# A change to a kernel

A Trainium2 kernel in raw Bass. Each change is traced through the code before it is run; then its result is given, and at the end why.

## The inputs

From the reference program:

~~~python
D_MODEL = 1024
BATCH = 1
SEQ = 256
DEPTH = 1
N_MIXERS = 3
N_LAYERS_A = len(range(0, DEPTH, N_MIXERS))
N_LAYERS_B = len(range(1, DEPTH, N_MIXERS))
N_LAYERS_C = len(range(2, DEPTH, N_MIXERS))
DEEPNORM_ALPHA = (2.0 * DEPTH) ** 0.25
DEEPNORM_BETA = (8.0 * DEPTH) ** -0.25
LN_EPS = 1e-5
A_HEADS = 8
A_HEAD_DIM = D_MODEL // A_HEADS
MOBA_BLOCK = 256
MOBA_TOPK = 3
MOBA_Q_CHUNK = 16
REL_BUCKETS = 32
REL_MAX_DIST = 128
B_GROUPS = 8
B_WIDTH = 2 * D_MODEL
B_CHUNK = 128
C_HEADS = 4
C_KEY_DIM = D_MODEL // 2
C_VAL_DIM = D_MODEL
C_DK = C_KEY_DIM // C_HEADS
C_DV = C_VAL_DIM // C_HEADS
C_GATE_RANK = 16
C_GATE_NORMALIZER = 16.0
C_CHUNK = 64
C_IN_WIDTH = 2 * C_KEY_DIM + 2 * C_VAL_DIM + C_GATE_RANK
N_EXPERTS = 32
TOP_K = 4
D_EXPERT = D_MODEL
SWIGLU_LIMIT = 7.0
SWIGLU_ALPHA = 1.702
MOE_ROW_BLOCK = 128
MIX_WIDTH = D_MODEL
HGRN_WIDTH = MIX_WIDTH // 2
HGRN_HEADS = 4
HGRN_HEAD_DIM = HGRN_WIDTH // HGRN_HEADS
CONV_WIDTH = MIX_WIDTH - HGRN_WIDTH
CONV_K = 3
def setup_inputs(seed=0):
    out = dict(first_inputs(seed))
    for name, value in second_inputs(seed + 1).items():
        if name != "x":
            out[name + "_2"] = value
    return out
def setup_inputs(seed=0):
    import zlib
    import numpy as np
    out = dict(_drawn_inputs(seed))
    spreads = {}
    factors = {'moe_b_gate_up': 8.0, 'moe_b_down': 7.851, 'hgrn_norm_g_2': 2.713}
    for name, (base, spread) in spreads.items():
        noise = np.random.default_rng([zlib.crc32(name.encode()), seed]).standard_normal(out[name].shape)
        drawn = base * np.exp(spread * noise) if base else spread * noise
        out[name] = __import__('jax').numpy.asarray(drawn.astype(out[name].dtype))
    for name, factor in factors.items():
        out[name] = (out[name] * factor).astype(out[name].dtype)
    return out
~~~

## The kernel

This version passes the check below. Parts that the changes do not touch are left out, as marked.

~~~python
from contextlib import ExitStack
import numpy as np
import concourse.bass as bass
from concourse import mybir
P = 128
T, D = 256, 1024
NT = T // P
KC = D // P
H = 8
N_EXP, TOPK, FE = 32, 4, 1024
CAP = 64
ITEMS = N_EXP + (T * TOPK - N_EXP) // CAP + 1
ICOLS = ITEMS + 1
HG = 4
CB = 4
FF = 2816
FB = FF // P
UPG = FB // 2
LEVELS = (1, 2, 4, 8, 16, 32, 64)
ALPHA = 2.0 ** 0.25
LN_EPS, RMS_EPS = 1e-5, 1e-6
# ... lines 22 to 25 left out
SLOTS = 8
# ... lines 27 to 67 left out
def build(nc, x, rel_bias, a_w_in, a_w_out, ln_g, ln_b, w_router, b_router, w_gu, b_gu, w_down, b_down,
# ... lines 69 to 72 left out
    with ExitStack() as ctx:
        def sb(name, shape, dt=f32):
            return ctx.enter_context(nc.sbuf_tensor(name, shape, dt))
        def sem(name):
            return ctx.enter_context(nc.semaphore(name))
        ring = sb("ring", [P, SLOTS * SLOT])
        cst = sb("cst", [P, CONSTS])
        vrow_a = sb("vrow_a", [P, P])
        vrow_b = sb("vrow_b", [36, P])
        vcol = sb("vcol", [P, 164])
        arena = sb("arena", [P, 18640])
        bank = [ctx.enter_context(nc.psum_tensor(f"bank{b}", [P, 512], f32)) for b in range(8)]
# ... lines 85 to 94 left out
        def slot(s, a):
            return ring[:, s * SLOT:(s + 1) * SLOT].rearrange("p (a b) -> p a b", a=a)
        ident, ones = const("ident"), const("ones")
        roots = [(n, 1) for n in range(6)] + [(6, 2 * HG)] + [(n + 7, 1) for n in range(7, 13)]
        variance, inv_root, newton = at(18560, 24), at(18584, 24), at(18608, 24)
        x_tok = at(0, NT, D)
# ... lines 101 to 111 left out
        rel_tab = at(14912, 512, rows=H)
        bucket_sb = at(15424, 512, rows=32)
        behind_sb = at(15936, 512, rows=H)
        relb_sb = at(16448, H, rows=32)
        stats = at(16460, NT, 2, 6)
        moments = at(16484, NT, 2)
        row_g = at(16512, D)
        row_b = at(17536, D)
        h1 = at(4096, NT, D)
# ... lines 121 to 160 left out
        x2 = at(0, NT, D)
# ... lines 162 to 165 left out
        q2 = at(6160, HG, T)
        lf = at(7184, HG, T)
        k2 = at(8208, HG, T)
        cum = at(9232, HG, T)
        cum2 = at(10256, HG, T)
        v2 = at(11280, NT, 512)
        sg2 = at(12304, NT, 512)
        zl = at(13328, HG, T)
        kl = at(14352, HG, T)
        ql = at(15376, HG, T)
# ... lines 176 to 184 left out
        gb = scratch(2560, CB, T)
        o_tok = at(13328, NT, 512)
        mixT = at(4112, HG, T)
        x3 = at(6160, NT, D)
        aT = at(8208, FB, T)
# ... lines 190 to 192 left out
        ss2 = at(16408, 16)
        sq_sum = at(16424, 16)
        y_out = at(2048, NT, D)
        x_in, const_in, rel_in, vrow_in = sem("x_in"), sem("const_in"), sem("rel_in"), sem("vrow_in")
        attn_w = [sem(f"attn_w{s}") for s in range(SLOTS)]
        moe_w = [sem(f"moe_w{s}") for s in range(6)]
        w2_in = [sem(f"w2_in{s}") for s in range(W2_SLOTS)]
# ... lines 200 to 202 left out
        rel_ps, rel_ready = sem("rel_ps"), sem("rel_ready")
        vcol_ps, vcol_ready = sem("vcol_ps"), sem("vcol_ready")
        xT_ps, xT_act, xT_dve = sem("xT_ps"), sem("xT_act"), sem("xT_dve")
        proj_ps, proj_act, proj_dve = sem("proj_ps"), sem("proj_act"), sem("proj_dve")
# ... lines 207 to 209 left out
        out_ps, h1_ready = sem("out_ps"), sem("h1_ready")
# ... lines 211 to 222 left out
        y_ready, prod_ready, moe_done = sem("y_ready"), sem("prod_ready"), sem("moe_done")
        var_ready, rough_ready = sem("var_ready"), sem("rough_ready")
        x2_ready, xn_ready = sem("x2_ready"), sem("xn_ready")
        hT_ps, hT_act, hT_dve = sem("hT_ps"), sem("hT_act"), sem("hT_dve")
        f_abs, lf_ready, lfm_ready, k_ready = sem("f_abs"), sem("lf_ready"), sem("lfm_ready"), sem("k_ready")
        f_log = sem("f_log")
# ... lines 229 to 235 stand in the diff
                                                     sem("x3_ready"))
        x_sq, up_ps, up_ready, up_sig, a_ready = (sem("x_sq"), sem("up_ps"), sem("up_ready"), sem("up_sig"),
                                                  sem("a_ready"))
        cv_ready = sem("cv_ready")
        down_ps, down_sq, y_done, out_done = sem("down_ps"), sem("down_sq"), sem("y_done"), sem("out_done")
        dve_step, act_step = sem("dve_step"), sem("act_step")
# ... lines 242 to 250 left out
        w2_loads = []
# ... lines 252 to 269 left out
        w2_count, seen = [], [0] * W2_SLOTS
# ... lines 271 to 275 left out
        def _(sp):
            sp.dma_start(x_tok, x.rearrange("(t p) d -> p t d", p=P)).then_inc(x_in, 16)
            sp.dma_start(cst[:, :], consts[:, :]).then_inc(const_in, 16)
            for s in range(6):
                sp.dma_start(slot(s, KC), a_w_in[:, s * 512:(s + 1) * 512].rearrange("(c p) n -> p c n", p=P)
                             ).then_inc(attn_w[s], 16)
            for g in range(2):
                sp.dma_start(slot(6 + g, KC), a_w_out[:, g * 512:(g + 1) * 512].rearrange("(c p) n -> p c n", p=P)
                             ).then_inc(attn_w[6 + g], 16)
            def load_expert(e, wait_slot):
                for s in range(6):
                    wait_slot(s)
                    if s < 4:
                        src = w_gu[bass.ds(e, 1), s * 256:(s + 1) * 256, :].rearrange("o (c p) n -> p (o c) n", p=P)
                        dst = slot(s, 2)
                    else:
                        src = w_down[bass.ds(e, 1), (s - 4) * 512:(s - 3) * 512, :].rearrange(
                            "o (c p) n -> p (o c) n", p=P)
# ... lines 294 to 300 stand in the diff
            n_items = sp.value_load(item_exp[0:1, ICOLS:ICOLS + 1], min_val=1, max_val=ITEMS)
            with sp.Fori(1, ITEMS) as i:
                with sp.If(i < n_items):
                    e = sp.value_load(item_exp[0:1, bass.ds(i, 1)], min_val=0, max_val=N_EXP - 1)
                    load_expert(e, lambda s: sp.wait_ge(w_used[s], i))
            def wait_used(n):
# ... lines 307 to 313 stand in the diff
            for n, (s, parts) in enumerate(w2_loads):
                if n == 0:
                    continue
                if n >= W2_SLOTS:
                    wait_used(n - W2_SLOTS)
                for dst, src in parts:
                    sp.dma_start(dst, src).then_inc(w2_in[s], 16)
            for t in range(NT):
                sp.wait_ge(y_done, t + 1)
                sp.dma_start(out[t * P:(t + 1) * P, :], y_out[:, t, :]).then_inc(out_done, 16)
            sp.wait_ge(out_done, 16 * NT)
        @block.gpsimd
        def _(pool):
            pool.dma_start(bucket_sb, buckets[:, :]).then_inc(rel_in, 16)
            pool.dma_start(behind_sb, behind[:, :]).then_inc(rel_in, 16)
            pool.dma_start(relb_sb, rel_bias[:, :]).then_inc(rel_in, 16)
            fc = ffn_conv.rearrange("j (f p) -> (j f) p", p=P)
            pool.dma_start(vrow_a[:, :], fc[0:P, :]).then_inc(vrow_in, 16)
            pool.dma_start(vrow_b[0:4, :], fc[P:132, :]).then_inc(vrow_in, 16)
            for start, rows, src in ((4, 8, pre_mix_g), (12, 8, pre_ffn_g)):
                pool.dma_start(vrow_b[start:start + rows, :], src.rearrange("(c p) -> c p", p=P)).then_inc(vrow_in, 16)
            pool.dma_start(vrow_b[20:32, :], conv_w.rearrange("j (c p) -> (j c) p", p=P)).then_inc(vrow_in, 16)
            pool.dma_start(vrow_b[32:36, :], hgrn_g.rearrange("(c p) -> c p", p=P)).then_inc(vrow_in, 16)
            pool.dma_start(row_g, row(ln_g[0, :], D)).then_inc(ln0_in, 16)
            pool.dma_start(row_b, row(ln_b[0, :], D)).then_inc(ln0_in, 16)
            pool.wait_ge(rel_ready, 1)
            pool.dma_start(rel_rows[:, :], rel_tab).then_inc(rel_stored, 16)
            pool.wait_ge(rel_stored, 16)
            rel_t = rel_rows.tensor
            pool.dma_start(bias[:, :, 0:P], bass.AP(rel_t, P, [[1, P], [2 * T, H], [1, P]])).then_inc(bias_in, 16)
            pool.dma_start(bias[:, :, P:3 * P], bass.AP(rel_t, 0, [[1, P], [2 * T, H], [1, 2 * P]])
                           ).then_inc(bias_in, 16)
            pool.wait_ge(prob_ready, H)
            pool.wait_ge(pt_ps, H)
# ... lines 348 to 350 left out
                pool.dma_start(bgu[q * 32:(q + 1) * 32, :], b_gu[:, q * 512:(q + 1) * 512]).then_inc(moe_small_in, 16)
            pool.dma_start(bdown, b_down[:, :]).then_inc(moe_small_in, 16)
            pool.wait_ge(h1_ready, NT)
            pool.dma_start(row_g, row(ln_g[1, :], D)).then_inc(ln1_in, 16)
            pool.dma_start(row_b, row(ln_b[1, :], D)).then_inc(ln1_in, 16)
            pool.dma_start(lev, levels[:, :, :]).then_inc(lev_in, 16)
# ... lines 357 to 376 stand in the diff
                    b = 2 * t + g
# ... lines 378 to 386 stand in the diff
                g, half = divmod(r, 2)
# ... lines 388 to 397 stand in the diff
                if g < 4:
                    for j in range(2):
                        col = (2 * half + j) * P
                        for c in range(KC):
                            last = mm(bank[b][:, j * T:(j + 1) * T], w[:, c, col:col + P], xT[:, c, :],
                                      start=c == 0, stop=c == KC - 1)
                else:
                    for c in range(KC):
                        last = mm(bank[b][:, :], xT[:, c, half * P:(half + 1) * P], w[:, c, :],
                                  start=c == 0, stop=c == KC - 1)
# ... lines 408 to 416 left out
            def turn_probs(h):
# ... lines 418 to 421 left out
                for j in range(3):
                    last = turn(b[:, j * P:(j + 1) * P], p[:, j * P:(j + 1) * P])
                last.then_inc(pt_ps, 1)
            def values(h):
                pe.wait_ge(pt_ready, h + 1)
                if h >= 2:
                    pe.wait_ge(o_ready, h - 1)
                b, p = bank[4 + h % 2], probT[:, h % 2, :]
                mm(b[:, 0:T], v_tok[:, 0, h * P:(h + 1) * P], p[:, 0:T], start=True, stop=True)
                mm(b[:, P:T], v_tok[:, 1, h * P:(h + 1) * P], p[:, T:3 * P], start=False, stop=True,
                   skip_group_check=True).then_inc(o_ps, 1)
# ... lines 433 to 438 stand in the diff
                turn_probs(h)
                if h + 2 < H:
# ... lines 441 to 449 stand in the diff
                    last.then_inc(out_ps, 1)
            for t in range(NT):
                pe.wait_ge(h1_ready, t + 1)
                for g in range(2):
                    b = 4 + 2 * t + g
                    for j in range(4):
                        last = turn(bank[b][:, j * P:(j + 1) * P], h1[:, t, (4 * g + j) * P:(4 * g + j + 1) * P])
# ... lines 457 to 504 left out
            with pe.Fori(0, ITEMS) as i:
                with pe.If(i < n_items):
# ... lines 507 to 510 left out
                    for q in range(4):
                        half = q % 2
                        mm(bank[q // 2][half * 64:half * 64 + 64, :], bias_sel[:, q, :], bgu, start=True, stop=False)
                    for c in range(KC):
# ... lines 515 to 517 left out
                        for q in range(4):
                            half = q % 2
# ... lines 520 to 536 left out
                    for c in range(KC):
                        if c % 4 == 0:
                            pe.wait_ge(moe_w[4 + c // 4], i * 16 + 16)
                        lhs = actT[:, c % 4, (c // 4) * 64:(c // 4) * 64 + 64]
# ... lines 541 to 553 left out
            pe.drain().then_inc(moe_done, 1)
            def turn_tokens(src, ready, ps):
                for t in range(NT):
                    pe.wait_ge(*ready(t))
                for b in range(4):
                    for j in range(2):
                        for t in range(NT):
                            last = turn(bank[b][:, j * T + t * P:j * T + (t + 1) * P],
                                        src[:, t, (2 * b + j) * P:(2 * b + j + 1) * P])
                    last.then_inc(ps, 1)
            def w2_wait(n):
                pe.wait_ge(w2_in[w2_loads[n][0]], w2_count[n])
                return slot(w2_loads[n][0], KC)
            def channels(w, dst, col):
                for c in range(KC):
                    last = mm(dst, w[:, c, col:col + P], hT[:, c, :], start=c == 0, stop=c == KC - 1)
                return last
# ... lines 571 to 588 stand in the diff
                    else:
# ... lines 590 to 601 stand in the diff
                for b in range(2):
                    for j in range(4):
                        h, t = 2 * b + j // 2, j % 2
# ... lines 605 to 611 stand in the diff
            last.then_inc(lv_ps, 1)
            pe.wait_ge(lv_ready, len(LEVELS) + 2)
            pe.wait_ge(gb_ready, 2)
            pe.wait_ge(v_ready, 2)
            for h in range(HG):
                mm(bank[0][:, h * P:(h + 1) * P], att[:, 2 * h, :], v2[:, 0, h * P:(h + 1) * P], start=True, stop=True)
                mm(bank[1][:, h * P:(h + 1) * P], att[:, 2 * h + 1, :], v2[:, 1, h * P:(h + 1) * P],
                   start=True, stop=False)
# ... lines 620 to 642 stand in the diff
            pe.wait_ge(hT_dve, 8)
            for g in range(UPG):
                w = w2_wait(9 + g)
                for j in range(2):
                    f = 2 * g + j
                    if f >= 2:
                        pe.wait_ge(up_ready, f - 1)
# ... lines 650 to 667 stand in the diff
            copy = nc.scalar.copy
            activate = nc.scalar.activation
            def rough_root(n):
                c, k = roots[n]
                act.wait_ge(var_ready, n + 1)
                link(activate(inv_root[:, c:c + k], variance[:, c:c + k], ACT.Ln))
                activate(inv_root[:, c:c + k], inv_root[:, c:c + k], ACT.Exp, scale=-0.5).then_inc(rough_ready, 1)
# ... lines 675 to 678 left out
            for r in range(0, 12, 2):
                act.wait_ge(proj_ps, r + 1)
                src = bank[(4 + r) % 8][:, :]
                if r < 8:
                    dst, h = (qT, r) if r < 4 else (kT, r - 4)
                    scale = float(P) ** -0.5 if r < 4 else 1.0
                    activate(dst[:, 2 * h:2 * h + 2, :], src.rearrange("p (c n) -> p c n", c=2), ACT.Copy,
                             scale=scale).then_inc(proj_act, 1)
                else:
                    copy(v_tok[:, 0, (r - 8) // 2 * 512:((r - 8) // 2 + 1) * 512], src).then_inc(proj_act, 1)
# ... lines 689 to 724 left out
            with act.Fori(0, ITEMS) as i:
                with act.If(i < n_items):
                    act.wait_ge(hg_ready, i + 1)
                    activate(sig, hg, ACT.Sigmoid, scale=SWI_ALPHA).then_inc(sig_ready, 1)
# ... lines 729 to 740 left out
            for t in range(NT):
                act.wait_ge(x2_ready, t + 1)
                activate(unused(t * D, D), x2[:, t, :], ACT.Square, accum_out=ss[:, t:t + 1]).then_inc(x_sq, 1)
            rough_root(4)
            rough_root(5)
            for b in (0, 2):
                act.wait_ge(hT_ps, b + 1)
                for j in range(2):
                    c = 2 * b + j
                    activate(hT[:, c, :], bank[b][:, j * T:(j + 1) * T], ACT.Copy,
                             scale=vcol[:, 132 + c:133 + c]).then_inc(hT_act, 1)
            for b in range(2):
                act.wait_ge(hT_ps, 4 + b + 1)
                z = zl[:, 2 * b:2 * b + 2, :].rearrange("p c n -> p (c n)")
                activate(z, bank[b][:, :], ACT.Abs).then_inc(f_abs, 1)
                act.wait_ge(f_abs, b + 1)
                link(activate(z, z, ACT.Exp, scale=-1.0))
                activate(z, z, ACT.Ln, bias=1.0).then_inc(f_log, 1)
            for b in range(2):
                act.wait_ge(lfm_ready, b + 1)
                z = k2[:, 2 * b:2 * b + 2, :]
                activate(z, z, ACT.Exp).then_inc(k_ready, 1)
            for b in range(2):
                act.wait_ge(hT_ps, 6 + b + 1)
                activate(kl[:, 2 * b:2 * b + 2, :].rearrange("p c n -> p (c n)"), bank[2 + b][:, :], ACT.Sigmoid
                         ).then_inc(q_sig, 1)
            for t in range(NT):
                act.wait_ge(hT_ps, 8 + t + 1)
                copy(v2[:, t, :], bank[4 + t][:, :]).then_inc(v_ready, 1)
            for t in range(NT):
                act.wait_ge(hT_ps, 10 + t + 1)
# ... lines 772 to 779 stand in the diff
                    copy(dst[:, 2 * b:2 * b + 2, :].rearrange("p c n -> p (c n)"), bank[banks + b][:, :]
                         ).then_inc(done, 1)
            decay(0)
            take(12, 0, gb, gb_ready)
            decay(1)
            take(14, 2, gc, gc_ready)
            for n in range(2, len(LEVELS) + 1):
                decay(n)
            act.wait_ge(o2_ps, 1)
            for t in range(NT):
                for h in range(HG):
                    last = activate(unused((t * HG + h) * P, P), bank[t][:, h * P:(h + 1) * P], ACT.Square,
                                    accum_out=ss[:, 2 + t * HG + h:3 + t * HG + h])
            last.then_inc(o2_sq, 1)
            rough_root(6)
            for g in range(2):
# ... lines 796 to 802 stand in the diff
                    if n % count == 0:
# ... lines 804 to 811 stand in the diff
                act.wait_ge(x3_ready, t + 1)
                activate(unused(t * D, D), x3[:, t, :], ACT.Square, accum_out=ss2[:, 4 + t:5 + t]).then_inc(x_sq, 1)
            rough_root(9)
            rough_root(10)
            for b in (0, 2):
                act.wait_ge(hT_ps, 18 + b + 1)
                for j in range(2):
                    c = 2 * b + j
                    activate(hT[:, c, :], bank[b][:, j * T:(j + 1) * T], ACT.Copy,
                             scale=vcol[:, 140 + c:141 + c]).then_inc(hT_act, 1)
            def sigmoid_gate(f):
                act.wait_ge(cv_ready, f + 1)
                activate(sgt[:, f % 2, :], cv[:, f % 2, 0:T], ACT.Sigmoid).then_inc(up_sig, 1)
            for f in range(FB):
                act.wait_ge(up_ps, f + 1)
                if f >= 2:
                    act.wait_ge(a_ready, f - 1)
# ... lines 829 to 833 left out
            sigmoid_gate(FB - 1)
            act.wait_ge(down_ps, 1)
            squares_of((down_ps, lambda n: n // 2 + 1), 2, (0, 1, 2, 3), down_sq)
            rough_root(11)
            rough_root(12)
        @block.vector
# ... lines 840 to 854 stand in the diff
                    dst, h = (qT, r) if r < 4 else (kT, r - 4)
                    scale = float(P) ** -0.5 if r < 4 else 1.0
                    ts(dst[:, 2 * h:2 * h + 2, :], src.rearrange("p (c n) -> p c n", c=2), scale, None, ALU.mult
                       ).then_inc(proj_dve, 1)
                else:
                    dve.tensor_copy(v_tok[:, 1, (r - 9) // 2 * 512:((r - 9) // 2 + 1) * 512], src
                                    ).then_inc(proj_dve, 1)
# ... lines 862 to 867 left out
            def normalise(h):
                dve.wait_ge(exp_ready, h + 1)
                p = prob[:, h % 2, :]
                link(dve.reciprocal(prob_inv[:, h, :], prob_sum[:, h, :]))
                ts(p[:, 0:P], p[:, 0:P], prob_inv[:, h, 0:1], None, ALU.mult)
                ts(p[:, P:3 * P], p[:, P:3 * P], prob_inv[:, h, 1:2], None, ALU.mult).then_inc(prob_ready, 1)
            row_max(0)
            for h in range(H):
# ... lines 876 to 908 stand in the diff
                                bank[b][:, :].rearrange("p (c n) -> p c n", c=4)).then_inc(h1T_dve, 1)
            dve.wait_ge(logit_ps, 1)
            for t in range(NT):
                last = tt(logit[:, t, :], bank[0][:, t * N_EXP:(t + 1) * N_EXP], br, ALU.add)
            link(last)
# ... lines 914 to 916 left out
            ts(gate_s, top8[:, :, 0], -1.0, None, ALU.mult).then_inc(top_ready, 1)
# ... lines 918 to 949 left out
            tt(blocks, blocks, const("first", N_EXP), ALU.max).then_inc(blocks_ready, 1)
# ... lines 951 to 955 left out
            stt(owner, const("item"), span[:, 1:2], from_first, ALU.is_lt, ALU.mult).then_inc(owner_ready, 1)
# ... lines 957 to 974 left out
            with dve.Fori(0, ITEMS) as i:
                with dve.If(i < n_items):
# ... lines 977 to 979 left out
                    for t in range(NT):
                        last = ts(selg[:, t, :], places, item_place[:, t, bass.ds(i, 1)],
# ... lines 982 to 984 left out
                    ts(hg, bank[0][:, :], SWI_LIMIT, None, ALU.min).then_inc(hg_ready, 1)
                    ts(hu, bank[1][:, :], SWI_LIMIT, -SWI_LIMIT, ALU.min, ALU.max).then_inc(gu_read, 1)
                    select_bias(i + 1)
                    dve.wait_ge(gu_read, i + 2)
                    stt(hu, hu, 1.0, hg, ALU.add, ALU.mult).then_inc(prod_ready, 1)
                    dve.wait_ge(prod_ready, i + 1)
                    dve.wait_ge(sig_ready, i + 1)
# ... lines 992 to 1003 stand in the diff
                ts(xn[:, t, :], x2[:, t, :], r, None, ALU.mult).then_inc(xn_ready, 1)
            for b in (1, 3):
                dve.wait_ge(hT_ps, b + 1)
                for j in range(2):
                    c = 2 * b + j
                    ts(hT[:, c, :], bank[b][:, j * T:(j + 1) * T], vcol[:, 132 + c:133 + c], None, ALU.mult
                       ).then_inc(hT_dve, 1)
            marks = ql.rearrange("p h t -> p (h t)")
            link(dve.memset(marks, 1.0))
            link(dve.memset(marks[:, 0:HG * T:64], 0.0))
            link(dve.memset(att, 0.0))
            for b in range(2):
                dve.wait_ge(f_log, b + 1)
                cols = slice(2 * b, 2 * b + 2)
                dst = lf[:, cols, :].rearrange("p c n -> p (c n)")
                link(stt(dst, bank[b][:, :], 0.0, zl[:, cols, :].rearrange("p c n -> p (c n)"),
                         ALU.min, ALU.subtract))
                tt(k2[:, cols, :].rearrange("p c n -> p (c n)"), dst, bank[b][:, :], ALU.subtract
                   ).then_inc(lfm_ready, 1)
            flat = lf.rearrange("p h t -> p (h t)")
# ... lines 1024 to 1035 stand in the diff
                cols = slice(2 * b, 2 * b + 2)
                stt(q2[:, cols, :].rearrange("p c n -> p (c n)"), bank[2 + b][:, :], float(P) ** -0.5,
                    kl[:, cols, :].rearrange("p c n -> p (c n)"), ALU.mult, ALU.mult).then_inc(q_ready, 1)
            for t in range(NT):
                dve.wait_ge(g_sig, t + 1)
                tt(sg2[:, t, :], sg2[:, t, :], bank[6 + t][:, :], ALU.mult).then_inc(g_ready, 1)
            dve.wait_ge(q_ready, 2)
            dve.wait_ge(lev_in, 16)
            def keep(n):
                for b in range(2):
                    dve.wait_ge(lv_ps, 2 * n + b + 1)
                    mask = lev[:, n:n + 1, :].to_broadcast([P, 4, P]).bitcast(u32)
# ... lines 1048 to 1072 stand in the diff
            dve.wait_ge(gc_ready, 2)
            for b in range(2):
                dve.wait_ge(hT_ps, 16 + b + 1)
                cols = slice(2 * b, 2 * b + 2)
                link(tt(cm[:, cols, 2:T + 2], gc[:, cols, :], bank[4 + b][:, :].rearrange("p (c n) -> p c n", c=2),
                        ALU.mult))
            dve.wait_ge(lv_ps, 2 * n + 3)
            dve.tensor_copy(att2.rearrange("p h n -> p (h n)"), bank[2][:, :]).then_inc(lv_ready, 1)
            dve.wait_ge(gb_ready, 2)
            for j in range(3):
                for c in range(CB):
# ... lines 1084 to 1089 left out
            for c in range(CB):
                tt(gb[:, c, :], gb[:, c, :], gc[:, c, :], ALU.mult).then_inc(conv_ready, 1)
            dve.wait_ge(o2_sq, 1)
            dve.wait_ge(g_ready, 2)
            r = root(6, ss[:, 2:10], 1.0 / P, RMS_EPS)
            for t in range(NT):
                for h in range(HG):
                    cols = slice(h * P, (h + 1) * P)
# ... lines 1098 to 1100 left out
            def rms_residual(n, t, sums, banks, gain, base, dst, ready):
                link(tt(sq_sum[:, t:t + 1], sums[0], sums[1], ALU.add))
                r = root(n, sq_sum[:, t:t + 1], 1.0 / D, RMS_EPS)
                for g in range(2):
                    cols = slice(g * 512, (g + 1) * 512)
                    last = stt(dst[:, t, cols], bank[banks[g]][:, :], r, gain[:, cols],
                               ALU.mult, ALU.mult)
                link(last)
                tt(dst[:, t, :], dst[:, t, :], base[:, t, :], ALU.add).then_inc(ready, 1)
# ... lines 1110 to 1116 stand in the diff
                r = root(9 + t, ss2[:, 4 + t:5 + t], 1.0 / D, RMS_EPS)
                ts(xn[:, t, :], x3[:, t, :], r, None, ALU.mult).then_inc(xn_ready, 1)
            for b in (1, 3):
                dve.wait_ge(hT_ps, 18 + b + 1)
                for j in range(2):
                    c = 2 * b + j
                    ts(hT[:, c, :], bank[b][:, j * T:(j + 1) * T], vcol[:, 140 + c:141 + c], None, ALU.mult
# ... lines 1124 to 1127 left out
            for f in range(FB):
# ... lines 1129 to 1145 left out
                tt(aT[:, f, :], y[:, 1, :], sgt[:, f % 2, :], ALU.mult).then_inc(a_ready, 1)
# ... lines 1147 to 1173 left out
~~~

## The check

Each version is built for the chip and then run in the instruction-level simulator with its race detector on. The run must end, and the outputs must be finite and agree with the reference within bounds. A version can fail by a data race, a semaphore race, a deadlock, NaN or inf, wrong values, a read of memory that it has not written, or a refusal by the build. The simulator fills memory that was never written with NaN and refuses most reads of bytes that still belong to an earlier tile. The race detector takes semaphore waits and drains, with what follows from them, as order. Queue order serves between TensorE's matmuls and transposes, except in the row-tile case below; on another engine it does not order a compute instruction's write after an earlier compute instruction's read, whatever the distance. It also counts as data races, when nothing orders them, two engines on one PSUM bank and 32-partition quadrant, reads included; two matmuls from different row tiles of one tiling mode into one bank and quadrant; and two Pool instructions in which different Q7 cores both read or both write the same 16 partitions, the cores being counted from each operand's start partition. A wait on an engine's compute instruction covers its earlier compute instructions. Most reads of SBUF or PSUM bytes last written under another tensor's name are refused, padding included.

## Change 1, to the kernel above

~~~diff
--- before.py
+++ after.py
@@ -229,7 +229,7 @@
         q_sig, q_ready, g_sig, g_ready, v_ready = (sem("q_sig"), sem("q_ready"), sem("g_sig"), sem("g_ready"),
                                                    sem("v_ready"))
         gb_ready, gc_ready, ch_read, conv_ready = sem("gb_ready"), sem("gc_ready"), sem("ch_read"), sem("conv_ready")
-        dec_ready, z_ready, kl_ready, ql_ready = sem("dec_ready"), sem("z_ready"), sem("kl_ready"), sem("ql_ready")
+        dec_ready, z_ready, ql_ready = sem("dec_ready"), sem("z_ready"), sem("ql_ready")
         lv_ps, lv_ready, o2_ps, o2_sq, o2_ready = (sem("lv_ps"), sem("lv_ready"), sem("o2_ps"), sem("o2_sq"),
                                                    sem("o2_ready"))
         mT_ps, mT_ready, mix_ps, mix_sq, x3_ready = (sem("mT_ps"), sem("mT_ready"), sem("mix_ps"), sem("mix_sq"),
@@ -294,7 +294,7 @@
                         dst = slot(s, 4)
                     sp.dma_start(dst, src).then_inc(moe_w[s], 16)
             load_expert(0, lambda s: sp.wait_ge(proj_ps, 2 * (s + 1)))
-            sp.wait_ge(out_ps, 2)
+            sp.wait_ge(out_ps, 3)
             for dst, src in w2_loads[0][1]:
                 sp.dma_start(dst, src).then_inc(w2_in[W2_FIRST], 16)
             sp.wait_ge(items_ready, 1)
@@ -307,7 +307,7 @@
                 if n < 7:
                     sp.wait_ge(hT_ps, 4 + 2 * (n + 1))
                 elif n < 9:
-                    sp.wait_ge(mix_ps, 2 * (n - 7 + 1))
+                    sp.wait_ge(mix_ps, n - 4)
                 else:
                     sp.wait_ge(up_ps, 2 * (n - 9 + 1))
             sp.wait_ge(moe_done, 1)
@@ -357,20 +357,12 @@
             pool.wait_ge(x2_ready, NT)
             pool.dma_start(row_g, row(post_mix_g, D)).then_inc(post_in, 16)
             pool.dma_start(row_b, row(post_ffn_g, D)).then_inc(post_in, 16)
-            pool.wait_ge(k_ready, 2)
-            pool.wait_ge(q_ready, 2)
-            for n in range(len(LEVELS)):
-                pool.wait_ge(z_ready, n + 1)
-                pool.wait_ge(lv_ps, 2 * (n + 1))
-                pool.tensor_tensor(kl, k2, zl, ALU.mult).then_inc(kl_ready, 1)
         @block.tensor
         def _(pe):
             mm = pe.matmul
             def turn(dst, src, rows=P):
                 return pe.transpose(dst, src, ident[0:rows, 0:rows])
             pe.wait_ge(const_in, 16)
-            pe.wait_ge(rel_in, 48)
-            mm(bank[7][0:H, :], relb_sb, bucket_sb, start=True, stop=True).then_inc(rel_ps, 1)
             pe.wait_ge(x_in, 16)
             for t in range(NT):
                 for g in range(2):
@@ -378,9 +370,6 @@
                     for j in range(4):
                         last = turn(bank[b][:, j * P:(j + 1) * P], x_tok[:, t, (4 * g + j) * P:(4 * g + j + 1) * P])
                     last.then_inc(xT_ps, 1)
-            pe.wait_ge(vrow_in, 96)
-            turn(bank[6][:, 0:P], vrow_a[:, :])
-            turn(bank[6][:, P:P + 36], vrow_b[:, :], 36).then_inc(vcol_ps, 1)
             pe.wait_ge(xT_act, 2)
             pe.wait_ge(xT_dve, 2)
             for r in range(12):
@@ -388,10 +377,14 @@
                 b = (4 + r) % 8
                 if half == 0:
                     pe.wait_ge(attn_w[g], 16)
-                if r == 2:
-                    pe.wait_ge(vcol_ready, 1)
-                if r == 3:
-                    pe.wait_ge(rel_ready, 1)
+                if r == 9:
+                    pe.wait_ge(rel_in, 48)
+                    pe.wait_ge(proj_act, 3)
+                    mm(bank[0][0:H, :], relb_sb, bucket_sb, start=True, stop=True).then_inc(rel_ps, 1)
+                    pe.wait_ge(vrow_in, 96)
+                    pe.wait_ge(proj_dve, 3)
+                    turn(bank[1][:, 0:P], vrow_a[:, :])
+                    turn(bank[1][:, P:P + 36], vrow_b[:, :], 36).then_inc(vcol_ps, 1)
                 if r >= 8:
                     pe.wait_ge(proj_dve if r % 2 else proj_act, (r - 8) // 2 + 1)
                 w = slot(g, KC)
@@ -433,6 +426,7 @@
             pe.wait_ge(proj_act, 6)
             pe.wait_ge(proj_dve, 6)
             pe.wait_ge(bias_in, 32)
+            pe.wait_ge(vcol_ready, 1)
             scores(0)
             scores(1)
             for h in range(H):
@@ -441,9 +435,9 @@
                     scores(h + 2)
                 values(h)
             pe.wait_ge(o_ready, H)
-            for g in range(2):
-                pe.wait_ge(attn_w[6 + g], 16)
-                for t in range(NT):
+            for t in range(NT):
+                for g in range(2):
+                    pe.wait_ge(attn_w[6 + g], 16)
                     for h in range(H):
                         last = mm(bank[2 * g + t][:, :], oT[:, h, t * P:(t + 1) * P], slot(6 + g, KC)[:, h, :],
                                   start=h == 0, stop=h == H - 1)
@@ -571,18 +565,11 @@
             turn_tokens(xn, lambda t: (xn_ready, t + 1), hT_ps)
             pe.wait_ge(hT_act, 4)
             pe.wait_ge(hT_dve, 4)
-            for n in range(7):
+            for n in range(4):
                 w = w2_wait(n)
-                if n == 4:
-                    pe.wait_ge(lfm_ready, 2)
-                if n == 5:
-                    pe.wait_ge(q_ready, 2)
-                if n == 6:
-                    pe.wait_ge(v_ready, 2)
-                first = (0, 2, 4, 6, 0, 2, 4)[n]
                 for half in range(2):
-                    b = bank[first + half]
-                    if n in (2, 3):
+                    b = bank[2 * n + half]
+                    if n >= 2:
                         for c in range(KC):
                             last = mm(b[:, :], hT[:, c, half * P:(half + 1) * P], w[:, c, :],
                                       start=c == 0, stop=c == KC - 1)
@@ -590,12 +577,12 @@
                         for j in range(2):
                             last = channels(w, b[:, j * T:(j + 1) * T], (2 * half + j) * P)
                     last.then_inc(hT_ps, 1)
-            pe.wait_ge(k_ready, 2)
-            pe.wait_ge(q_ready, 2)
-            pe.wait_ge(g_ready, 2)
-            for n in range(1 + len(LEVELS)):
-                if n:
-                    pe.wait_ge(kl_ready, n)
+            def level(n):
+                if n == 0:
+                    pe.wait_ge(k_ready, 2)
+                    pe.wait_ge(q_ready, 2)
+                    pe.wait_ge(g_ready, 2)
+                else:
                     pe.wait_ge(ql_ready, n)
                     pe.wait_ge(lv_ready, n)
                 ks, qs = (k2, q2) if n == 0 else (kl, ql)
@@ -605,7 +592,20 @@
                         last = mm(bank[6 + b][:, j * P:(j + 1) * P], ks[:, h, t * P:(t + 1) * P],
                                   qs[:, h, t * P:(t + 1) * P], start=True, stop=True)
                     last.then_inc(lv_ps, 1)
-            pe.wait_ge(ql_ready, len(LEVELS) + 2)
+            done = 0
+            for n in range(4, 7):
+                w = w2_wait(n)
+                pe.wait_ge(*((lfm_ready, 2), (q_ready, 2), (v_ready, 2))[n - 4])
+                for half in range(2):
+                    for j in range(2):
+                        last = channels(w, bank[2 * (n - 4) + half][:, j * T:(j + 1) * T], (2 * half + j) * P)
+                        if j == 1:
+                            last.then_inc(hT_ps, 1)
+                        if 4 * (n - 4) + 2 * half + j >= 3 and done <= len(LEVELS):
+                            level(done)
+                            done += 1
+            assert done == 1 + len(LEVELS)
+            pe.wait_ge(ql_ready, len(LEVELS) + 1)
             pe.wait_ge(gc_ready, 2)
             for h in range(HG):
                 last = mm(bank[2][:, h * P:(h + 1) * P], kl[:, h, 0:P], ql[:, h, P:T], start=True, stop=True)
@@ -620,23 +620,29 @@
                 last = mm(bank[1][:, h * P:(h + 1) * P], att2[:, h, :], v2[:, 0, h * P:(h + 1) * P],
                           start=False, stop=True)
             last.then_inc(o2_ps, 1)
+            def mix(t, g, chunks):
+                w = slot(w2_loads[7 + g][0], KC)
+                for c in chunks:
+                    lhs = mixT[:, c, t * P:(t + 1) * P] if c < HG else gb[:, c - HG, t * P:(t + 1) * P]
+                    last = mm(bank[2 + 2 * t + g][:, :], lhs, w[:, c, :], start=c == HG, stop=c == HG - 1)
+                return last
+            pe.wait_ge(conv_ready, CB)
+            for g in range(2):
+                w2_wait(7 + g)
+                for t in range(NT):
+                    mix(t, g, range(HG, KC))
             pe.wait_ge(o2_ready, 1)
             for g in range(2):
                 for j in range(2):
                     for t in range(NT):
                         h = 2 * g + j
-                        last = turn(bank[(3, 6)[g]][:, j * T + t * P:j * T + (t + 1) * P],
+                        last = turn(bank[6 + g][:, j * T + t * P:j * T + (t + 1) * P],
                                     o_tok[:, t, h * P:(h + 1) * P])
                 last.then_inc(mT_ps, 1)
             pe.wait_ge(mT_ready, 4)
-            pe.wait_ge(conv_ready, CB)
-            for g in range(2):
-                w = w2_wait(7 + g)
-                for t in range(NT):
-                    for c in range(KC):
-                        lhs = mixT[:, c, t * P:(t + 1) * P] if c < HG else gb[:, c - HG, t * P:(t + 1) * P]
-                        last = mm(bank[2 * g + t][:, :], lhs, w[:, c, :], start=c == 0, stop=c == KC - 1)
-                    last.then_inc(mix_ps, 1)
+            for t in range(NT):
+                for g in range(2):
+                    mix(t, g, range(HG)).then_inc(mix_ps, 1)
             pe.wait_ge(x3_ready, NT)
             turn_tokens(xn, lambda t: (xn_ready, NT + t + 1), hT_ps)
             pe.wait_ge(hT_act, 8)
@@ -650,18 +656,25 @@
                     b = bank[4 + f % 2]
                     channels(w, b[:, 0:T], j * P)
                     channels(w, b[:, T:2 * T], 256 + j * P).then_inc(up_ps, 1)
-            for c in range(FB):
+            def down(c, t):
+                w = slot(w2_loads[9 + UPG + c // 4][0], 4)
+                for g in range(2):
+                    last = mm(bank[2 * t + g][:, :], aT[:, c, t * P:(t + 1) * P],
+                              w[:, c % 4, g * 512:(g + 1) * 512], start=c == 0, stop=c == FB - 1)
+                return last
+            tail = FB - 4
+            for c in range(tail):
                 if c % 4 == 0:
-                    n = 9 + UPG + c // 4
-                    pe.wait_ge(w2_in[w2_loads[n][0]], w2_count[n])
-                    w = slot(w2_loads[n][0], 4)
+                    w2_wait(9 + UPG + c // 4)
                 pe.wait_ge(a_ready, c + 1)
                 for t in range(NT):
-                    for g in range(2):
-                        last = mm(bank[2 * t + g][:, :], aT[:, c, t * P:(t + 1) * P],
-                                  w[:, c % 4, g * 512:(g + 1) * 512], start=c == 0, stop=c == FB - 1)
-                        if c == FB - 1 and g == 1:
-                            last.then_inc(down_ps, 1)
+                    down(c, t)
+            w2_wait(9 + UPG + FB // 4)
+            pe.wait_ge(a_ready, FB)
+            for t in range(NT):
+                for c in range(tail, FB):
+                    last = down(c, t)
+                last.then_inc(down_ps, 1)
         @block.scalar
         def _(act):
             link = Link(act, act_step)
@@ -772,8 +785,7 @@
                 activate(sg2[:, t, :], bank[6 + t][:, :], ACT.Sigmoid).then_inc(g_sig, 1)
             def decay(n):
                 act.wait_ge(dec_ready, n + 1)
-                link(activate(zl, zl, ACT.Abs))
-                activate(zl, zl, ACT.Exp, scale=-1.0).then_inc(z_ready, 1)
+                activate(zl, zl, ACT.Exp).then_inc(z_ready, 1)
             def take(ps, banks, dst, done):
                 for b in range(2):
                     act.wait_ge(hT_ps, ps + b + 1)
@@ -796,7 +808,7 @@
                 act.wait_ge(mT_ps, g + 1)
                 for j in range(2):
                     h = 2 * g + j
-                    activate(mixT[:, h, :], bank[(3, 6)[g]][:, j * T:(j + 1) * T], ACT.Copy,
+                    activate(mixT[:, h, :], bank[6 + g][:, j * T:(j + 1) * T], ACT.Copy,
                              scale=vcol[:, 160 + h:161 + h]).then_inc(mT_ready, 1)
             def squares_of(ps, count, banks, done):
                 for n, b in enumerate(banks):
@@ -804,8 +816,7 @@
                         act.wait_ge(ps[0], ps[1](n))
                     last = activate(unused(n * 512, 512), bank[b][:, :], ACT.Square, accum_out=ss2[:, n:n + 1])
                     last.then_inc(done, 1)
-            act.wait_ge(mix_ps, 4)
-            squares_of((mix_ps, lambda n: 4), 4, (0, 2, 1, 3), mix_sq)
+            squares_of((mix_ps, lambda n: n + 2), 2, (2, 3, 4, 5), mix_sq)
             rough_root(7)
             rough_root(8)
             for t in range(NT):
@@ -840,15 +851,16 @@
         def _(dve):
             link = Link(dve, dve_step)
             tt, ts, stt = dve.tensor_tensor, dve.tensor_scalar, dve.scalar_tensor_tensor
-            dve.wait_ge(rel_ps, 1)
-            tt(rel_tab, bank[7][0:H, :], behind_sb, ALU.add).then_inc(rel_ready, 1)
             for b in (1, 3):
                 dve.wait_ge(xT_ps, b + 1)
                 dve.tensor_copy(xT[:, 4:8, (b // 2) * P:(b // 2 + 1) * P],
                                 bank[b][:, :].rearrange("p (c n) -> p c n", c=4)).then_inc(xT_dve, 1)
-            dve.wait_ge(vcol_ps, 1)
-            dve.tensor_copy(vcol[:, :], bank[6][:, 0:164]).then_inc(vcol_ready, 1)
             for r in range(1, 12, 2):
+                if r == 9:
+                    dve.wait_ge(rel_ps, 1)
+                    tt(rel_tab, bank[0][0:H, :], behind_sb, ALU.add).then_inc(rel_ready, 1)
+                    dve.wait_ge(vcol_ps, 1)
+                    dve.tensor_copy(vcol[:, :], bank[1][:, 0:164]).then_inc(vcol_ready, 1)
                 dve.wait_ge(proj_ps, r + 1)
                 src = bank[(4 + r) % 8][:, :]
                 if r < 8:
@@ -876,33 +888,43 @@
                 if h + 1 < H:
                     row_max(h + 1)
                 normalise(h)
-            def root(n, src, scale, eps):
+            def root_of(n, src, scale, eps):
+                c, k = roots[n]
+                ts(variance[:, c:c + k], src, scale, eps, ALU.mult, ALU.add).then_inc(var_ready, 1)
+            def refine(n):
                 c, k = roots[n]
                 v, y, w = (a[:, c:c + k] for a in (variance, inv_root, newton))
-                ts(v, src, scale, eps, ALU.mult, ALU.add).then_inc(var_ready, 1)
                 dve.wait_ge(rough_ready, n + 1)
                 link(tt(w, y, y, ALU.mult))
                 link(tt(w, w, v, ALU.mult))
                 link(ts(w, w, -0.5, 1.5, ALU.mult, ALU.add))
                 link(tt(y, y, w, ALU.mult))
                 return y
-            def layer_norm(z, t, n, ready):
-                for g in range(2):
-                    last = dve.bn_stats(stats[:, t, g, :], z[:, g * 512:(g + 1) * 512])
-                link(last)
-                link(dve.bn_aggr(moments[:, t, :], stats[:, t, :, :].rearrange("p a b -> p (a b)")))
-                r = root(n, moments[:, t, 1:2], 1.0, LN_EPS)
-                link(ts(z, z, moments[:, t, 0:1], r, ALU.subtract, ALU.mult))
-                link(tt(z, z, row_g, ALU.mult))
-                tt(z, z, row_b, ALU.add).then_inc(ready, 1)
+            def root(n, src, scale, eps):
+                root_of(n, src, scale, eps)
+                return refine(n)
+            def layer_norm(z, base, banks, n, done, ready):
+                def moments_of(t):
+                    dve.wait_ge(*done(t))
+                    for g in range(2):
+                        cols = slice(g * 512, (g + 1) * 512)
+                        last = stt(z[:, t, cols], base[:, t, cols], ALPHA, banks[2 * g + t][:, :], ALU.mult, ALU.add)
+                    link(last)
+                    for g in range(2):
+                        last = dve.bn_stats(stats[:, t, g, :], z[:, t, g * 512:(g + 1) * 512])
+                    link(last)
+                    link(dve.bn_aggr(moments[:, t, :], stats[:, t, :, :].rearrange("p a b -> p (a b)")))
+                    root_of(n + t, moments[:, t, 1:2], 1.0, LN_EPS)
+                def scale(t):
+                    r = refine(n + t)
+                    link(stt(z[:, t, :], z[:, t, :], moments[:, t, 0:1], row_g, ALU.subtract, ALU.mult))
+                    stt(z[:, t, :], z[:, t, :], r, row_b, ALU.mult, ALU.add).then_inc(ready, 1)
+                moments_of(0)
+                moments_of(1)
+                scale(0)
+                scale(1)
             dve.wait_ge(ln0_in, 32)
-            dve.wait_ge(out_ps, 4)
-            for t in range(NT):
-                for g in range(2):
-                    cols = slice(g * 512, (g + 1) * 512)
-                    last = stt(h1[:, t, cols], x_tok[:, t, cols], ALPHA, bank[2 * g + t][:, :], ALU.mult, ALU.add)
-                link(last)
-                layer_norm(h1[:, t, :], t, t, h1_ready)
+            layer_norm(h1, x_tok, bank[0:4], 0, lambda t: (out_ps, 2 * t + 2), h1_ready)
             for b in (5, 7):
                 dve.wait_ge(h1T_ps, b - 3)
                 dve.tensor_copy(h1T[:, 4:8, (b // 2 - 2) * P:(b // 2 - 1) * P],
@@ -992,12 +1014,7 @@
                     tt(act_e.rearrange("p c n -> p (c n)"), hu, sig, ALU.mult).then_inc(act_ready, 1)
             dve.wait_ge(moe_done, 1)
             dve.wait_ge(ln1_in, 32)
-            for t in range(NT):
-                for g in range(2):
-                    cols = slice(g * 512, (g + 1) * 512)
-                    last = stt(x2[:, t, cols], h1[:, t, cols], ALPHA, bank[4 + 2 * g + t][:, :], ALU.mult, ALU.add)
-                link(last)
-                layer_norm(x2[:, t, :], t, 2 + t, x2_ready)
+            layer_norm(x2, h1, bank[4:8], 2, lambda t: (moe_done, 1), x2_ready)
             for t in range(NT):
                 dve.wait_ge(x_sq, t + 1)
                 r = root(4 + t, ss[:, t:t + 1], 1.0 / D, RMS_EPS)
@@ -1024,12 +1041,14 @@
             link(dve.tensor_tensor_scan(cum.rearrange("p h t -> p (h t)"), marks, flat, 0.0, ALU.mult, ALU.add))
             link(dve.memset(marks[:, 64:HG * T:128], 1.0))
             link(dve.tensor_tensor_scan(cum2.rearrange("p h t -> p (h t)"), marks, flat, 0.0, ALU.mult, ALU.add))
+            def squares(buffer, n):
+                return buffer.rearrange("p h t -> p (h t)").rearrange("p (a b) -> p a b", b=2 * LEVELS[n])
             def decays(n):
+                src, dst = squares(cum if LEVELS[n] < 64 else cum2, n), squares(zl, n)
                 m = LEVELS[n]
-                src = (cum if m < 64 else cum2).rearrange("p h t -> p (h t)").rearrange("p (a b) -> p a b", b=2 * m)
-                mid = src[:, :, m - 1:m].to_broadcast([P, HG * T // (2 * m), 2 * m])
-                dst = zl.rearrange("p h t -> p (h t)").rearrange("p (a b) -> p a b", b=2 * m)
-                tt(dst, src, mid, ALU.subtract).then_inc(dec_ready, 1)
+                mid = src[:, :, m - 1:m].to_broadcast([P, HG * T // (2 * m), m])
+                tt(dst[:, :, 0:m], mid, src[:, :, 0:m], ALU.subtract)
+                tt(dst[:, :, m:2 * m], src[:, :, m:2 * m], mid, ALU.subtract).then_inc(dec_ready, 1)
             decays(0)
             for b in range(2):
                 dve.wait_ge(q_sig, b + 1)
@@ -1048,25 +1067,28 @@
                     last = dve.copy_predicated(att[:, 4 * b:4 * b + 4, :], mask,
                                                bank[6 + b][:, :].rearrange("p (a n) -> p a n", a=4))
                 last.then_inc(lv_ready, 1)
-            def queries(n):
+            def decayed(n):
+                m = LEVELS[n]
                 dve.wait_ge(z_ready, n + 1)
-                tt(ql, q2, zl, ALU.mult).then_inc(ql_ready, 1)
+                tt(squares(kl, n)[:, :, 0:m], squares(k2, n)[:, :, 0:m], squares(zl, n)[:, :, 0:m], ALU.mult)
+                tt(squares(ql, n)[:, :, m:2 * m], squares(q2, n)[:, :, m:2 * m], squares(zl, n)[:, :, m:2 * m],
+                   ALU.mult).then_inc(ql_ready, 1)
+                dve.wait_ge(ql_ready, n + 1)
             for n in range(len(LEVELS)):
-                dve.wait_ge(lv_ps, 2 * n + 2)
-                queries(n)
+                if n:
+                    dve.wait_ge(lv_ps, 2 * n + 2)
+                decayed(n)
+                if n + 1 < len(LEVELS):
+                    decays(n + 1)
+                else:
+                    link(tt(zl[:, :, 0:P], cum2[:, :, P - 1:P].to_broadcast([P, HG, P]), cum2[:, :, 0:P],
+                            ALU.subtract))
+                    dve.tensor_copy(zl[:, :, P:T], cum2[:, :, P:T]).then_inc(dec_ready, 1)
                 keep(n)
-                if n + 1 < len(LEVELS):
-                    dve.wait_ge(kl_ready, n + 1)
-                    dve.wait_ge(ql_ready, n + 1)
-                    decays(n + 1)
             n = len(LEVELS)
-            dve.wait_ge(kl_ready, n)
-            dve.wait_ge(ql_ready, n)
-            link(tt(zl[:, :, 0:P], cum2[:, :, 0:P], cum2[:, :, P - 1:P].to_broadcast([P, HG, P]), ALU.subtract))
-            dve.tensor_copy(zl[:, :, P:T], cum2[:, :, P:T]).then_inc(dec_ready, 1)
             dve.wait_ge(lv_ps, 2 * n + 2)
             dve.wait_ge(z_ready, n + 1)
-            tt(kl[:, :, 0:P], k2[:, :, 0:P], zl[:, :, 0:P], ALU.mult).then_inc(ql_ready, 1)
+            tt(kl[:, :, 0:P], k2[:, :, 0:P], zl[:, :, 0:P], ALU.mult)
             tt(ql[:, :, P:T], q2[:, :, P:T], zl[:, :, P:T], ALU.mult).then_inc(ql_ready, 1)
             keep(n)
             link(dve.memset(cm[:, :, 0:2], 0.0))
@@ -1110,7 +1132,7 @@
             dve.wait_ge(post_in, 32)
             for t in range(NT):
                 dve.wait_ge(mix_sq, 2 * t + 2)
-                rms_residual(7 + t, t, (ss2[:, 2 * t:2 * t + 1], ss2[:, 2 * t + 1:2 * t + 2]), (t, 2 + t), row_g, x2, x3,
+                rms_residual(7 + t, t, (ss2[:, 2 * t:2 * t + 1], ss2[:, 2 * t + 1:2 * t + 2]), (2 + 2 * t, 3 + 2 * t), row_g, x2, x3,
                              x3_ready)
             for t in range(NT):
                 dve.wait_ge(x_sq, NT + t + 1)
~~~

### Trace

1. Hunks in order.
 - Semaphores: `kl_ready` is dropped.
 - SP: the first load of `w2_loads` waits `out_ps` 3 instead of 2; reloads of the slots of loads 7 and 8 wait `mix_ps` `n - 4`.
 - Pool: the loop making `kl` is removed.
 - PE start: the rel matmul moves from bank 7 to bank 0 and the vcol turns from bank 6 to bank 1, both to `r == 9`; `vcol_ready` is now waited before `scores(0)`.
 - PE output projection: loop order becomes t, then g.
 - PE projections: n = 0..3 run plainly on banks 0–7; n = 4..6 interleave with `level(done)` on banks 6 and 7.
 - PE mix: banks 2..5, gb chunks first, turns in banks 6 and 7.
 - PE down: the tail of four chunks is split by t.
 - ACT: `decay` loses Abs; the mixT source and `squares_of` banks follow the moves.
 - DVE: rel/vcol copies move; `root` is split; `layer_norm` is pipelined; `decays` works by halves; `decayed` replaces `queries`; residual banks become 2..5.

2. Rel and vcol move. Does the bank 0 matmul collide with projection r = 4? r = 4 uses bank (4+4)%8 = 0 and is evacuated by ACT as the third of r = 0, 2, 4; `pe.wait_ge(proj_act, 3)` covers it. Bank 1 holds r = 5, the third DVE evacuation, covered by `proj_dve` 3. DVE issues r = 1, 3, 5, 7 before its `r == 9` waits, so PE receives what it waits for. PE's matmul precedes its own r = 9 projection, so DVE can proceed. Later users of banks 0 and 1 sit behind `bias_in` (after `rel_ready`) and `vcol_ready`. Closed.

3. Output projection. The order is (t0,g0), (t0,g1), (t1,g0), (t1,g1). Slot 6 is last read at the third group, so SP's wait for 3 covers a reload there. DVE's `(out_ps, 2 * t + 2)` is 2 for t = 0, meaning banks 0 and 2, which are `banks[2 * g + t]`. This matches.

4. `layer_norm`. `moments_of(0)` and `moments_of(1)` increment `var_ready` to n+1 and n+2; ACT's `rough_root(n)` calls come in that order, and `refine` waits `rough_ready` n+1. Does the pair of fused operations keep the value? (z − mean)·g, then ·r + b, is the same formula. The first stt is linked before the second reads z. Closed.

5. `decays` values. cum falls along time, being a sum of negative logs. `mid - src` for the first half and `src - mid` for the second are both ≤ 0, so Exp without Abs gives the old exp(−|.|). For m = 1, shapes are [P, 512, 1]; for m = 64, [P, 8, 64] from cum2. The final copy of `cum2[:, :, P:T]` is negative too. Closed.

6. Halves in `decayed`. Is the unwritten half of kl and ql ever uninitialised? kl holds the sigmoid output over all of it and ql holds marks, both written in full and finite. The masked `keep` copies the level's pairs. Was `k_ready` lost with the Pool block? DVE waits `z_ready` n+1, from ACT after its `k_ready` instructions; a wait covers that engine's earlier ones. The overwrite of kl after DVE's q2 read sits behind `dve.wait_ge(q_ready, 2)`. `decays(n + 1)` overwrites zl after `dve.wait_ge(ql_ready, n + 1)`. Rewriting kl and ql after PE's level n reads is covered by `lv_ps` 2n+2. Closed.

7. Level interleaving, by numbers. `turn_tokens` brings `hT_ps` to 4, and n = 0..3 bring it to 12. The counter is `4 * (n - 4) + 2 * half + j`.
 - Counter 1 (n = 4): `hT_ps` 13.
 - Counter 3: `hT_ps` 14, then `level(0)`, done = 1.
 - Counter 4 (n = 5, half 0, j 0): no increment, `level(1)`.
 - Counter 5: `hT_ps` 15, `level(2)`.
 - Counter 6 (half 1, j 0): no increment, `level(3)`.
 - Counter 7: `hT_ps` 16, `level(4)`.
 Levels 0..7 fall on counters 3..10, so the assert holds.

8. Can each level get its operands at that point? `level(n)` waits `ql_ready` n, which `decayed(n - 1)` makes after `z_ready` n, which ACT's `decay(n - 1)` makes. ACT's order is `decay(0)`, `take(12, 0, gb, gb_ready)`, `decay(1)`, `take(14, 2, gc, gc_ready)`, then `decay(2)` onwards.
 - `level(1)`: `decay(0)`, available.
 - `level(2)`: `decay(1)`, after take(12), which waits `hT_ps` 13 and 14, both posted by counter 3. Available.
 - `level(3)`: needs `ql_ready` 3, so `decayed(2)`, so `z_ready` 3, so `decay(2)`. That stands behind take(14), whose `act.wait_ge(hT_ps, ps + b + 1)` asks for 15 and then 16.

9. Is 16 posted before PE reaches `level(3)`? `hT_ps` 16 is attached to the counter 7 matmul (n = 5, half 1, j 1). `level(3)` is called after counter 6, and PE's `pe.wait_ge(ql_ready, 3)` stands ahead of counter 7 in the same instruction stream. No other increment of `hT_ps` occurs in this stretch. PE waits for DVE's third `ql_ready`; DVE waits for ACT's third `z_ready`; ACT waits for PE's sixteenth `hT_ps`. The cycle closes and no schedule breaks it. The Trainium skill (Debugging Trainium Hangs) names unsatisfiable semaphore waits as a usual cause of a hang.

10. Could another `z_ready` or `ql_ready` increment fill the count? `z_ready` rises once per `decay`, reaching 2 before take(14). `ql_ready` rises once per `decayed`, reaching 2. The extra increment at n = 7 comes after the loop. The counts stand.

11. Remaining places, briefly. Mix banks 2..5 start at c == HG and stop at HG − 1, one group per bank; SP's waits of 3 and 4 on `mix_ps` release slots after their t = 1 use. Residual banks (2+2t, 3+2t) match `bank[2 + 2 * t + g]`. Down: tail = 18, and `w2_wait(9 + UPG + 5)` covers chunks 20 and 21, while 18 and 19 belong to a load awaited at c = 16. These close.

12. Weighing: the early-phase moves are covered by waits, and the halved decays keep their values. The cycle in steps 8–9 is certain and comes before any output. The run should stall with PE at `level(3)`, ACT in the second `take` and DVE in `decayed(2)`.

Verdict before the run: it deadlocks (chance of passing: 3 in 100).

### Result

The version deadlocked.

~~~text
DeadlockException: Deadlock detected!
simulate(): machine quiescent with 23 timeline(s) still parked — deadlock:
  core 0 I-169: parked on SemWait { wait: SyncWait { sync_type: semaphore, id: 191, ant_name: Some("hT_ps"), wait_mode: sem_ge_imm, wait_value: Some(16), wait_reg: None }, receive_overhead_ns: 0 }
  core 0 I-1876: parked on SemWait { wait: SyncWait { sync_type: semaphore, id: 191, ant_name: Some("hT_ps"), wait_mode: sem_ge_imm, wait_value: Some(16), wait_reg: None }, receive_overhead_ns: 8 }
  core 0 I-2486: parked on SemWait { wait: SyncWait { sync_type: semaphore, id: 209, ant_name: Some("z_ready"), wait_mode: sem_ge_imm, wait_value: Some(3), wait_reg: None }, receive_overhead_ns: 7 }
[cut]
~~~

## Trying a fix

Steps 8 and 9 already found this fault. I-2486, parked on `z_ready` 3, is DVE in `decayed(2)`. Of the two waits on `hT_ps` 16, one is ACT's second `take`; the other is likely SP's slot wait. The message is cut before PE's line. A repair must put `decay(2)` ahead of that take.

~~~diff
--- before.py
+++ after.py
@@ -795,6 +795,7 @@
             take(12, 0, gb, gb_ready)
             decay(1)
+            decay(2)
             take(14, 2, gc, gc_ready)
-            for n in range(2, len(LEVELS) + 1):
+            for n in range(3, len(LEVELS) + 1):
                 decay(n)
             act.wait_ge(o2_ps, 1)
~~~

`level(3)` now needs only `decay(2)`, which waits for `dec_ready` 3 and so for `level(1)`. The next matmul posts `hT_ps` 16, the take passes, and `decay(3)` serves `level(4)`. Counts stay the same, and banks 2 and 3 are not reused before `gc_ready` 2. The main risk is a fault in the later, never reached phases, such as the mix banks or an alias in left-out lines; their printed waits balance. Chance of passing: 86 in 100.

The patched version passed the check.

The run confirms that the cycle is gone and that no second fault shows in the check; it was not run on a chip. The patch cures the fault and keeps the interleaving; the copies into `gc` now come behind `decay(2)`. "A repair must" is false: starting levels at count 4 puts `level(3)` after count 7's increment. "needs only `decay(2)`" is false too: `level(3)` also waits for `lv_ready` 3.

## Why change 1 failed

The rule comes from the code: each engine runs its stream in order, so an increment that a wait depends on, through other engines too, must not stand behind that wait in its own stream.

ACT's order of `decay` and `take` also stood in the passing kernel. There all seven projections preceded every level, so the projection counter reached 18 without any help from `decay(2)`.

A chip would hang too: the Trainium skill on debugging hangs lists unsatisfiable semaphore waits as a cause (not run).

The trace in hindsight. The forecast before the run was right, by the real cause. Steps 8 and 9 decided it, on the counts of step 7, which hold when recounted.

Step 3's "Slot 6" rested on a guess, since the value of `W2_FIRST` is left out. Step 4's order of early `rough_root` calls and step 6's masks also rested on left-out lines. The patched version keeps those lines unchanged, so its pass settles those doubts for the check.

To carry over. When work of one engine is interleaved into a stream that also posts a counter, list for each inserted wait the producer's own queue up to that point, and check that none of its earlier waits needs, directly or through other engines, an increment that stands after the insertion.
